# A change to a kernel

A Trainium2 kernel in raw Bass. Each change is traced through the code before it is run; then its result is given, and at the end why.

## The inputs

From the reference program:

~~~python
D_MODEL = 1024
BATCH = 1
SEQ = 1024
DEPTH = 1
DEC_BATCH = 1
DEC_SEQ = 32
PAST_LEN = 128
CHUNK = 64
PLE_DIM = 256
MIX_WIDTH = D_MODEL
CONV_CH = MIX_WIDTH // 2
POOL_CH = MIX_WIDTH - CONV_CH
CONV_K = 31
POOL_WINDOWS = (2, 4, 8, 16)
N_POOL_GROUPS = len(POOL_WINDOWS)
POOL_GROUP = POOL_CH // N_POOL_GROUPS
POOL_HIST = max(POOL_WINDOWS) - 1
IN_COLS = 2 * CONV_CH + POOL_CH
N_EXPERT_GROUPS = 4
EXPERTS_PER_GROUP = 8
N_EXPERTS = N_EXPERT_GROUPS * EXPERTS_PER_GROUP
TOP_K = 2
D_EXPERT = D_MODEL // 2
DISPATCH_BLOCK = 128
EPS = 1e-6
kernel_name = "hybrid_conv_pool_hmoe_stream_step"
~~~

The reference program's inputs, by name, type and shape:

~~~text
x_prompt: float32 [1, 1024, 1024]
x_sample: float32 [1, 32, 1024]
state_conv: float32 [1, 1, 30, 512]
state_pool: float32 [1, 1, 15, 512]
p_prompt: float32 [1, 1, 1024, 256]
p_sample: float32 [1, 1, 32, 256]
g_mix: float32 [1, 1024]
w_in: float32 [1, 1024, 1536]
w_dw: float32 [1, 31, 512]
b_dw: float32 [1, 512]
g_conv_ln: float32 [1, 512]
b_conv_ln: float32 [1, 512]
w_pw: float32 [1, 512, 512]
b_pw: float32 [1, 512]
w_pool: float32 [1, 4, 128, 128]
pool_scale: float32 [1, 512]
w_out: float32 [1, 1024, 1024]
g_ffn: float32 [1, 1024]
w_route_group: float32 [1, 1024, 4]
b_route_group: float32 [1, 4]
w_route_expert: float32 [1, 1024, 32]
b_route_expert: float32 [1, 32]
w_exp_gate: float32 [1, 32, 1024, 512]
w_exp_up: float32 [1, 32, 1024, 512]
w_exp_down: float32 [1, 32, 512, 1024]
g_ple: float32 [1, 1024]
w_ple_gate: float32 [1, 1024, 1024]
b_ple_gate: float32 [1, 1024]
w_ple_proj: float32 [1, 256, 1024]
g_final: float32 [1024]
~~~

## The kernel

This version passes the check below. Parts that the changes do not touch are left out, as marked.

~~~python
from contextlib import ExitStack
import concourse.bass as bass
from concourse import mybir
F32, F32R = mybir.dt.float32, mybir.dt.float32r
BF16, I32 = mybir.dt.bfloat16, mybir.dt.int32
ACT, ALU, AX = mybir.ActivationFunctionType, mybir.AluOpType, mybir.AxisListType
P = 128
D, SEQ, DEC, CH = 1024, 1024, 32, 512
PLE, TAPS, POOL_HIST, POOL_GROUPS = 256, 31, 15, 4
CONV_HIST = TAPS - 1
GROUPS, PER_GROUP, D_EXP = 4, 8, 512
EXPERTS = GROUPS * PER_GROUP
EPS = 1e-6
KD = D // P
KE = D_EXP // P
KC = CH // P
GAP = 32
SAMPLE = SEQ + GAP
TILES = (SAMPLE + DEC + P - 1) // P
ROWS = TILES * P
COLS = SAMPLE + DEC
CHUNKS = 3
CHUNK_AT = (0, 384, 640, COLS)
assert GAP >= CONV_HIST
P_BDW, P_GLN, P_BLN, P_BPW, P_SCALE = TAPS, TAPS + 1, TAPS + 2, TAPS + 3, TAPS + 4
P_CHIST = TAPS + 5
P_PHIST = P_CHIST + CONV_HIST
P_ALL = P_PHIST + POOL_HIST
BLOCK, SIDES = 64, P // 64
QUAD = 32
QUARTERS, TURNS = P // QUAD, BLOCK // QUAD
MAX_BLOCKS = (SEQ + DEC + BLOCK - 1) // BLOCK
MAX_EXTRA = 2 * (SEQ + DEC) // BLOCK
ITEMS = EXPERTS + MAX_EXTRA
PIECE = 2048
SLOTS = 3
FIXED = 3
assert FIXED == QUARTERS - 1
LINE = 8
LINES = -(-ITEMS // LINE)
FIRST = 1 << 22
NEAREST = 1.5 * BLOCK * 2 ** 23
LATE = 4
def matmul3(pe, out, x_hi, x_lo, w_hi, w_lo, start, stop):
    pe.matmul(out, x_hi, w_hi, start=start, stop=False)
    pe.matmul(out, x_hi, w_lo, start=False, stop=False)
    return pe.matmul(out, x_lo, w_hi, start=False, stop=stop)
GU, DOWN = (0, 1, 2, 3), (4, 5)
PIECES = GU + DOWN
LANDED = (16,) * len(PIECES)
USED_AT = (0, 0, 1, 1, 2, 3)
def piece_from(eng, S, s, dst, e, loaded):
    if s in GU:
# ... lines 54 to 61 stand in the diff
        eng.wait_ge(S.raw_loaded[s], (n - 1) * LANDED[s])
    if type(n) is not int:
        eng.sem_inc(S.waits_met, 1)
    if type(n) is not int or n >= 3:
        eng.wait_ge(S.w_ready[s], n - 1)
    if type(n) is not int:
        eng.sem_inc(S.waits_met, 1)
    piece_from(eng, S, s, S.raw[:, slot, s, :], e, S.raw_loaded[s])
def copy_piece(eng, S, n, s, items):
    eng.wait_ge(S.raw_loaded[s], n * LANDED[s])
    eng.wait_ge(S.w_used[USED_AT[s]], items)
    raw = S.raw[:, bass.ds((n + 1) % 2, 1), s, :]
    copy = eng.copy if s in (0, 2, 4) else eng.tensor_copy
    copy(S.work[s][:, :], raw).then_inc(S.w_ready[s], 1)
def gather_tokens(pool, S, i):
    if type(i) is int and i == 0:
        ids = [S.item_tokens[:, g, 0:1] for g in range(TURNS)]
    else:
        pool.tensor_copy(S.ids[:, :], S.item_tokens[:, :, bass.ds(i, 1)].rearrange("p g o -> p (g o)")).then_inc(S.ids_ready, 1)
        pool.wait_ge(S.ids_ready, i)
        pool.sem_inc(S.waits_met, 1)
        ids = [S.ids[:, g:g + 1] for g in range(TURNS)]
    for g in range(TURNS):
        pool.indirect_dma_start(out=S.x_tokens[:, g, :], out_offset=None,
                                in_=S.h2_rows.rearrange("t (q n) -> (t q) n", q=QUARTERS),
                                in_offset=bass.IndirectOffsetOnAxis(ap=ids[g], axis=0)).then_inc(S.x_gathered, 16)
def gate_lo(dve, S, s):
    dve.tensor_tensor(S.ple_lo[s][:, :], S.raw[:, 1, s, :], S.ple_hi[s][:, :].bitcast(F32), ALU.subtract).then_inc(S.ple_split, 1)
def gather_y(pool, S, t):
    for k, (dst, got) in enumerate(((S.room[0:2], S.y1_in), (S.room[2:4], S.y2_in))):
        pool.indirect_dma_start(out=dst[t % 2], out_offset=None, in_=S.y_rows[:, :],
                                in_offset=bass.IndirectOffsetOnAxis(ap=S.out_row[:, k, t:t + 1], axis=0)).then_inc(got[t % 2], 16)
def late_project(pe, S, t, ps, halves=(0, 1)):
    pe.wait_ge(S.proj_w_loaded, 32)
    for h in halves:
        for k in range(PLE // P):
            half = slice(h * 512, (h + 1) * 512)
            last = pe.matmul(ps[:, half], S.p_late[:, t - LATE, k, :], S.late_w[:, k, half], start=(k == 0), stop=(k == PLE // P - 1))
    if halves[-1] == 1:
        last.then_inc(S.late_projected, 1)
def late_leave(act, S, t, ps):
    act.wait_ge(S.late_projected, t - LATE + 1)
    act.activation(S.late_rows[t - LATE], ps, ACT.Copy).then_inc(S.late_left, 1)
# ... lines 105 to 124 left out
def next_tap(count, of):
    for v, n in enumerate(of):
# ... lines 127 to 129 left out
def front(nc, S, i):
    A_PAD, U_PAD = CONV_HIST, POOL_HIST
    x_prompt, x_sample = i["x_prompt"], i["x_sample"]
    chunk = [slice(CHUNK_AT[n], CHUNK_AT[n + 1]) for n in range(CHUNKS)]
    width = [CHUNK_AT[n + 1] - CHUNK_AT[n] for n in range(CHUNKS)]
    part = [slice(ts[0] * P, min((ts[-1] + 1) * P, COLS)) for ts in GROUP_TILES]
    part_width = [s.stop - s.start for s in part]
    rows_of = [min(P, COLS - t * P) for t in range(TILES)]
    half = lambda h: slice(h * HALF, (h + 1) * HALF)
    with ExitStack() as ctx:
        sb = lambda n, s, d=F32, at=ctx: at.enter_context(nc.sbuf_tensor(n, s, d))
        sem = lambda n: S.stack.enter_context(nc.semaphore(n))
# ... lines 142 to 145 left out
        S.rstd_ffn = rstd2
# ... lines 147 to 153 left out
        with ExitStack() as first:
            h_hi, h_lo = sb("h_hi", [P, KD, COLS], F32R, first), sb("h_lo", [P, KD, COLS], F32R, first)
            w_raw, w_hi, w_lo = {}, {}, {}
            for s in PARTS:
                w_raw[s] = sb(f"w_in_raw_{s}", [P, KD, P], F32, first)
                w_hi[s] = sb(f"w_in_hi_{s}", [P, KD, P], F32R, first)
                w_lo[s] = sb(f"w_in_lo_{s}", [P, KD, P], F32R, first)
            sig = [sb(f"sigmoid_gate{n}", [P, width[n]], F32, first) for n in range(CHUNKS)]
            u_ext = sb("u_ext", [P, U_PAD + COLS], F32, first)
            sums = [sb(f"window_sum{j}", [P, U_PAD + COLS], F32, first) for j in range(2)]
            inv, count = sb("window_by_count", [P, POOL_GROUPS, 16], F32, first), sb("count", [P, 16], F32, first)
            rows = sb("param_rows", [P_ALL, CH], F32, first)
            tail = sb("state_tail", [P, KC, 90], F32, first)
# ... lines 167 to 195 left out
        x_loaded = [sem(f"x_loaded{j}") for j in range(3)]
        gain_loaded, par_loaded, const_set = sem("gain_loaded"), sem("par_loaded"), sem("const_set")
        squared, mean_ready, rstd_ready = S.squared[0], S.mean_ready[0], S.rstd_ready[0]
        norm_ready, turned, hi_ready, lo_ready = sem("norm_ready"), S.turned, S.hi_ready, S.lo_ready
        side_turned, side_left = sem("side_turned"), sem("side_left")
        w_loaded, w_hi_ready, w_split, z_ready = (
            {s: sem(f"{n}_{s}") for s in PARTS} for n in ("w_in_loaded", "w_in_hi_ready", "w_in_split", "z_ready"))
        inv_step = sem("inv_step")
        sig_ready, a_ready, a_whole, tail_read = S.sig_ready, sem("a_ready"), sem("a_whole"), sem("tail_read")
        conv_step, conv_done = sem("conv_step"), sem("conv_done")
        product_ready, product_added, taps_left = sem("product_ready"), sem("product_added"), sem("taps_left")
        u_left, u_whole, window_step, pool_done = sem("u_left"), sem("u_whole"), sem("window_step"), sem("pool_done")
        wo_loaded, wo_hi_ready, wo_split = [sem(f"w_out_loaded{h}") for h in range(2)], sem("w_out_hi_ready"), sem("w_out_split")
        mean_sum, centred, sq_ready, var_sum = sem("mean_sum"), sem("centred"), sem("sq_ready"), sem("var_sum")
        var_ready, ln_ready, diag_ready, bc_ready, scaled = (sem(n) for n in (
            "var_ready", "ln_rstd_ready", "diag_ready", "rstd_broadcast", "scaled"))
        c_ready, o_ready, o_hi_ready, o_left = sem("c_ready"), sem("o_product"), sem("o_hi_ready"), sem("o_left")
        out_ready, added, x2_loaded = sem("out_product"), sem("added"), S.x2_loaded
        row_loaded = sem("row_loaded")
        squared2, mean2, rstd2_ready, h2_ready = S.squared[1], S.mean_ready[1], S.rstd_ready[1], sem("h2_ready")
        h2_turned, h2t_ready = sem("h2_turned"), sem("h2t_ready")
        x2_stored, h2_stored = [sem(f"x2_stored{j}") for j in range(3)], [sem(f"h2_stored{j}") for j in range(2)]
        S.x2_stored, S.h2_stored = x2_stored, h2_stored
        last_ready, last_turned, last_left = sem("last_rows_ready"), sem("last_rows_turned"), sem("last_rows_left")
        taps_of = [(c, slice(0, SPLIT)) for c in range(KC)] + [(c, slice(SPLIT, COLS)) for c in range(KC)]
        with nc.Block(no_gpsimd_drain=True) as block:
            @block.sync
            def _(sp):
# ... lines 224 to 246 left out
                for at, part in ((0, i["w_dw"][0]), (P_BDW, i["b_dw"]), (P_GLN, i["g_conv_ln"]), (P_BLN, i["b_conv_ln"]),
                                 (P_BPW, i["b_pw"]), (P_SCALE, i["pool_scale"]), (P_CHIST, i["state_conv"][0, 0]),
                                 (P_PHIST, i["state_pool"][0, 0])):
                    sp.dma_start(rows[at:at + part.shape[0], :], part).then_inc(par_loaded, 16)
# ... lines 251 to 262 left out
                with sp.Fori(EXPERTS * BLOCK // P, ITEMS * BLOCK // P) as e:
                    sp.dma_start(S.y_rows[bass.ds(e * P, P), :].rearrange("p (j n) -> p j n", n=P),
                                 S.zero[:, :].unsqueeze(1).to_broadcast([P, KD, P])).then_inc(S.y_cleared, 16)
                rest = ITEMS * BLOCK % P
                sp.dma_start(S.y_rows[ITEMS * BLOCK - rest:ITEMS * BLOCK, :].rearrange("p (j n) -> p j n", n=P),
# ... lines 268 to 313 left out
                for t in range(TILES):
# ... lines 315 to 320 left out
                    if t == TILES - 2:
                        sp.wait_ge(S.state_stored, 4 * 16)
                        sp.wait_ge(o_left, BLOCKS * PARTED)
                        for s in PIECES:
                            load_piece(sp, S, s, 1, 0, slice(1, 2))
# ... lines 326 to 329 left out
            def _(pool):
                pool.memset(S.ident[:, :], 0.0).then_inc(const_set, 1)
                pool.wait_ge(const_set, 1)
                pool.affine_select(out=S.ident[:, :], in_=S.ident[:, :], compare_op=ALU.not_equal, fill=1.0,
# ... lines 334 to 357 left out
                def add_taps(count):
                    for _ in range(count):
# ... lines 360 to 362 left out
                        of = lambda q: product[q % 2][:, 0:cols.stop - cols.start]
# ... lines 364 to 367 left out
                        elif j == 0:
# ... lines 369 to 371 left out
                            pool.tensor_tensor(out, of(0), of(1), ALU.add).then_inc(product_added, 1)
                        else:
                            pool.wait_ge(product_ready, TAPS_BEFORE[v] + j + 2)
                            pool.wait_ge(product_added, ADDS_BEFORE[v] + j)
                            pool.tensor_tensor(out, out, of(j + 1), ALU.add).then_inc(product_added, 1)
# ... lines 377 to 414 left out
            def _(act):
# ... lines 416 to 420 left out
                def take_hi(t, j):
                    n, q = rows_of[t], 2 * t + j
                    act.wait_ge(turned, q + 1)
                    act.activation(h_hi[:, j * KH:(j + 1) * KH, t * P:t * P + n],
                                   turn_bank[q % 3][:, :].rearrange("p (k n) -> p k n", n=P)[:, :, 0:n], ACT.Copy)\
                       .then_inc(hi_ready, 1)
                def par_leave():
                    act.wait_ge(side_turned, 1)
                    act.activation(S.par[:, :, :], taps_bank[:, 0:KC * P_ALL].rearrange("p (k n) -> p k n", n=P_ALL), ACT.Copy)\
# ... lines 430 to 432 left out
                def split_w(c, s):
# ... lines 434 to 436 left out
                    act.activation(w_hi[s][:, :, :], w_raw[s][:, :, :], ACT.Copy).then_inc(w_hi_ready[s], 1)
# ... lines 438 to 443 left out
                def us(c, n):
# ... lines 445 to 448 left out
                    act.activation(u_ext[:, U_PAD + CHUNK_AT[n]:U_PAD + CHUNK_AT[n + 1]], u_bank[n][:, 0:width[n]],
                                   ACT.Copy).then_inc(u_left, 1)
                def u_tail(c):
                    act.wait_ge(u_left, (c + 1) * CHUNKS)
                    act.activation(u_ext[:, SAMPLE:SAMPLE + POOL_HIST], S.par[:, c, P_PHIST:P_ALL], ACT.Copy).then_inc(u_whole, 1)
                    act.activation(tail[:, c, 2 * CONV_HIST:2 * CONV_HIST + POOL_HIST], u_ext[:, SEQ:SEQ + POOL_HIST], ACT.Copy)
                    act.activation(tail[:, c, 2 * CONV_HIST + POOL_HIST:90], u_ext[:, SAMPLE + DEC:SAMPLE + DEC + POOL_HIST],
                                   ACT.Copy).then_inc(tail_read, 1)
                made = [0]
                def products(count):
                    for _ in range(count):
# ... lines 460 to 470 left out
                        act.activation(product[j % 2][:, 0:cols.stop - cols.start], a_ext[c][:, cols.start + k:cols.stop + k], ACT.Copy,
                                       scale=S.par[:, c, k:k + 1]).then_inc(product_ready, 1)
                        made[0] += 1
                def a_tail(c):
                    act.wait_ge(a_whole, c + 1)
                    a = a_ext[c]
                    act.activation(tail[:, c, 0:CONV_HIST], a[:, SEQ:SEQ + CONV_HIST], ACT.Copy)
                    act.activation(tail[:, c, CONV_HIST:2 * CONV_HIST], a[:, SAMPLE + DEC:SAMPLE + DEC + CONV_HIST],
                                   ACT.Copy).then_inc(tail_read, 1)
                def w_out_hi(j):
# ... lines 481 to 485 left out
                    act.activation(wo_hi[:, k:k + KH, half(h)], wo_raw[h][:, k:k + KH, :], ACT.Copy).then_inc(wo_hi_ready, 1)
# ... lines 487 to 496 left out
                def o_to_hi(m, first, last):
                    if m == 1 and first == 0:
                        act.wait_ge(wo_split, 2)
                    if m >= 2 and first == 0:
                        act.wait_ge(out_ready, 2 * (GROUP_TILES[m - 2][-1] + 1))
                    for n in range(first, last):
                        b, q = BLOCK_ORDER[n], m * BLOCKS + n
                        act.wait_ge(o_ready, q + 1)
                        of = o_hi[m % 2][:, (b + KC) % KD, 0:part_width[m]]
                        if b < KC:
                            act.activation(of, o_bank[q % 2][:, 0:part_width[m]], ACT.Copy,
                                           scale=S.par[:, b, P_SCALE:P_SCALE + 1]).then_inc(o_hi_ready, 1)
                        else:
                            act.activation(of, o_bank[q % 2][:, 0:part_width[m]], ACT.Identity,
# ... lines 511 to 517 left out
                def h2t_leave(t, j):
# ... lines 519 to 521 left out
                    act.activation(h2_t[:, j * KH:(j + 1) * KH, :], h2t_bank[:, :].rearrange("p (k n) -> p k n", n=P), ACT.Copy)\
                       .then_inc(h2t_ready, 1)
                def last_leave(j):
                    act.wait_ge(last_turned, j + 1)
                    act.wait_ge(out_ready, 2 * GROUP_TILES[4][0])
                    act.activation(last_t[:, j * KH:(j + 1) * KH, :], last_bank[j].rearrange("p (k n) -> p k n", n=P), ACT.Copy)\
                       .then_inc(last_left, 1)
                def side_leave():
                    act.wait_ge(side_turned, 2)
                    act.activation(state_rows, h2t_bank[0:90, :], ACT.Copy).then_inc(side_left, 1)
# ... lines 532 to 745 left out
            def _(dve):
# ... lines 747 to 755 left out
                def take_lo(t, j):
                    n, q = rows_of[t], 2 * t + j
                    dve.wait_ge(hi_ready, q + 1)
                    at = (slice(None), slice(j * KH, (j + 1) * KH), slice(t * P, t * P + n))
# ... lines 760 to 775 left out
                def taps(count):
                    for _ in range(count):
# ... lines 778 to 781 left out
                        src, w = a_ext[c][:, cols.start + k:cols.stop + k], S.par[:, c, k:k + 1]
                        base = STEPS_BEFORE[v]
                        if k == 0:
# ... lines 785 to 790 left out
                            dve.tensor_scalar(acc, src, w, S.par[:, c, P_BDW:P_BDW + 1], ALU.mult, ALU.add).then_inc(conv_step, 1)
                        else:
                            dve.wait_ge(conv_step, base + k)
                            last = k == VEC_TAPS[v] - 1
                            dve.scalar_tensor_tensor(conv[:, c, cols] if last else acc, src, w, acc, ALU.mult, ALU.add)\
# ... lines 796 to 798 left out
                def window(c, e):
# ... lines 800 to 803 left out
                    src = u_ext if e == 0 else sums[(e - 1) % 2]
                    if e <= c:
                        d = 1 << e
                        first = 2 * d - 1
                        dve.tensor_tensor(sums[e % 2][:, first:], src[:, first:], src[:, first - d:U_PAD + COLS - d], ALU.add)\
# ... lines 809 to 811 left out
                    dve.tensor_tensor(src[:, U_PAD:U_PAD + 16], src[:, U_PAD:U_PAD + 16], inv[:, c, :], ALU.mult)\
# ... lines 813 to 815 left out
                    dve.scalar_tensor_tensor(pooled[:, c, :], src[:, U_PAD:], 1.0 / (2 << c), u_ext[:, U_PAD:],
# ... lines 817 to 832 left out
                def diagonals(m):
# ... lines 834 to 836 left out
                    for j, t in enumerate(GROUP_TILES[m]):
                        n = rows_of[t]
                        dve.tensor_scalar(diag[j][0:n, 0:n], S.ident[0:n, 0:n], ln_rstd[0:n, t:t + 1], None, ALU.mult)\
# ... lines 840 to 1111 left out
            def _(pe):
                def turn(t):
                    n = rows_of[t]
                    pe.wait_ge(norm_ready, t + 1)
                    for j in range(2):
# ... lines 1117 to 1119 left out
                        for k in range(j * KH, (j + 1) * KH):
                            at = (k % KH) * P
                            last = pe.transpose(turn_bank[q % 3][:, at:at + n], xn[t % DEEP][0:n, k * P:(k + 1) * P],
                                                S.ident[0:n, 0:n])
# ... lines 1124 to 1147 left out
                def par_turn():
                    pe.wait_ge(par_loaded, 8 * 16)
                    for c in range(KC):
                        last = pe.transpose(taps_bank[:, c * P_ALL:(c + 1) * P_ALL], rows[:, c * P:(c + 1) * P], S.ident[0:P_ALL, 0:P_ALL])
                    last.then_inc(side_turned, 1)
                turn(0)
                turn(1)
                turn(2)
                z_products(0, "g", 0)
                turn(3)
                turn(4)
                z_products(0, "a", 0)
                z_products(0, "g", 1)
                turn(5)
                turn(6)
                par_turn()
                z_products(0, "a", 1)
                turn(7)
                turn(8)
# ... lines 1167 to 1187 left out
                def side_turn():
                    pe.wait_ge(tail_read, 2 * KC)
                    pe.wait_ge(u_left, KC * CHUNKS)
                    for c in range(KC):
                        last = pe.transpose(h2t_bank[0:90, c * P:(c + 1) * P], tail[:, c, :], S.ident[:, :])
# ... lines 1193 to 1218 left out
                def o_products(m, first, last_of):
                    w = part_width[m]
                    for n in range(first, last_of):
# ... lines 1222 to 1236 left out
                def out_products(t, h, ks=range(KD)):
# ... lines 1238 to 1244 left out
                    for k in ks:
                        of = slice(j * P, j * P + n)
                        last = matmul3(pe, out_bank[h][0:n, :], o_hi[m % 2][:, k, of], o_lo[m % 2][:, k, of],
# ... lines 1248 to 1250 left out
                def turn2(t, j):
# ... lines 1252 to 1255 left out
                    for k in range(KH):
                        at = (j * KH + k) * P
                        last = pe.transpose(h2t_bank[:, k * P:(k + 1) * P], h2[t % 2][:, at:at + P], S.ident[:, :])
# ... lines 1259 to 1264 left out
                def last_turn(j):
# ... lines 1266 to 1271 left out
                    for k in range(KH):
                        at = (j * KH + k) * P
                        last = pe.transpose(last_bank[j][:, k * P:(k + 1) * P], last_rows[:, at:at + P], S.ident[:, :])
# ... lines 1275 to 1364 left out
def tables(sb):
# ... lines 1366 to 1375 left out
    t.experts, t.lanes = (sb(name, [P, n // LINE, 2 * T, LINE], BF16) for name, n in (("experts_by_row", E), ("lanes_by_row", BLOCK)))
    t.numbers = sb("numbers_by_row", [P, LINES, 2 * T, LINE], BF16)
    return t
def routing_tables(pool, S):
# ... lines 1380 to 1384 left out
    iota(t.limit[:, :], [[BLOCK, MAX_BLOCKS - 1]], BLOCK, 0)
    iota(t.own_lane[:, :], [[0, 1]], 0, BLOCK)
# ... lines 1387 to 1394 left out
    pool.memset(t.valid_by_block[:, :, :], float(BLOCK))
# ... lines 1396 to 1398 left out
    pool.memset(t.sums[:, 2 * E:], float(BLOCK))
# ... lines 1400 to 1402 left out
    for e in range(FIXED):
        pool.memset(t.tie_row[:, e:e + 1], float(FIRST >> e))
        quarter = QUARTERS - 1 - e
        pool.affine_select(out=t.own_quarter[:, :], in_=t.own_quarter[:, :], compare_op=ALU.is_ge, fill=float(quarter - 1),
                           base=-quarter * QUAD, pattern=[[0, 1]], channel_multiplier=1)
# ... lines 1408 to 1412 left out
    for rows in (t.valid, t.valid_by_block):
        pool.affine_select(out=rows[:, :, T - 1], in_=rows[:, :, T - 1], compare_op=ALU.is_ge, fill=0.0,
                           base=-GAP, pattern=[[0, 2]], channel_multiplier=1).then_inc(made, 1)
    pool.wait_ge(made, 3 + FIXED)
    for rows in (t.valid, t.valid_by_block):
        pool.affine_select(out=rows[:, :, T - 1], in_=rows[:, :, T - 1], compare_op=ALU.is_ge, fill=0.0,
# ... lines 1419 to 1421 left out
    iota(t.lanes[:, :, :, :], by_line(BLOCK // LINE, -1), 0, 0)
    iota(t.numbers[:, :, :, :], by_line(LINES, BLOCK), BLOCK, 0)
def routing(nc, S):
    T, E, G, C8 = TILES, EXPERTS, GROUPS, PER_GROUP
    with ExitStack() as ctx:
        sb = lambda n, s, d=F32: ctx.enter_context(nc.sbuf_tensor(n, s, d))
        sem = lambda n: S.stack.enter_context(nc.semaphore(n))
# ... lines 1429 to 1432 left out
        at_row = sb("at_row", [P, BLOCK // LINE, 2 * T, LINE], BF16)
        row_parts = [sb(f"row_token_part{j}", [P, 2 * T, BLOCK], BF16) for j in range(2)]
# ... lines 1435 to 1451 left out
        item_list, tokens_low = flat[0:BLOCK, 0:ITEMS], flat[:, P:P + TURNS * ITEMS].rearrange("p (g i) -> p g i", g=TURNS)
# ... lines 1453 to 1463 left out
        ps_ids = ps_rank[:, :, :, :].rearrange("p b t j -> p (b t j)")[:, 0:TURNS * ITEMS].rearrange("p (g i) -> p g i", g=TURNS)
# ... lines 1465 to 1469 left out
        p_turned, p_left, projected, proj_left = sem("p_turned"), sem("p_left"), sem("projected"), sem("proj_left")
        proj_stored = S.proj_stored
        exp_ready = sem("exp_ready")
        chain, to_exp, to_rank, ranked = sem("route_chain"), sem("to_exp"), sem("to_rank"), sem("ranked")
        to_place, placed, quarters_set = sem("to_place"), sem("placed"), sem("quarters_set")
        bc = lambda ap, shape: ap.to_broadcast(shape)
        with nc.Block(no_gpsimd_drain=True) as block:
            @block.sync
            def _(sp):
# ... lines 1479 to 1481 left out
                for s in PIECES:
                    piece_from(sp, S, s, S.work[s], slice(0, 1), S.first_loaded[s // DOWN[0]])
# ... lines 1484 to 1486 left out
                sp.wait_ge(S.y_cleared, 16 * (ITEMS * BLOCK // P - EXPERTS * BLOCK // P) + 16)
            @block.gpsimd
            def _(pool):
                for g in range(TURNS):
                    copied = pool.tensor_copy(quarters[:, g, :].rearrange("p (q b) -> p q b", b=QUAD),
                                              S.ident[:, g * QUAD:(g + 1) * QUAD].unsqueeze(1).to_broadcast([P, QUARTERS, QUAD]))
# ... lines 1493 to 1497 left out
            def _(act):
                def leave_p(t):
# ... lines 1500 to 1503 left out
                    act.activation(out, ps_pt[t % 2][:, :, :], ACT.Copy).then_inc(p_left, 1)
                def leave_proj(t, halves=(0, 1)):
                    if t >= SLOTS:
                        act.wait_ge(proj_stored[t % SLOTS], t // SLOTS * 16)
                    for h in halves:
                        half = slice(h * 512, (h + 1) * 512)
                        act.wait_ge(projected, 2 * t + h + 1)
                        act.activation(proj_out[t % SLOTS][:, half], ps_proj[:, half], ACT.Copy).then_inc(proj_left, 1)
# ... lines 1512 to 1528 left out
            def _(pe):
                def turn_p(t):
# ... lines 1531 to 1536 left out
                    for k in range(KP):
                        last = pe.transpose(ps_pt[t % 2][:, k, :], p_rows[:, t, k * P:(k + 1) * P], S.ident[:, :])
                    last.then_inc(p_turned, 1)
                def project(t, h, ks=range(KP)):
# ... lines 1541 to 1544 left out
                    for k in ks:
                        half = slice(h * 512, (h + 1) * 512)
# ... lines 1547 to 1562 left out
                def list_tokens(j):
                    for a in range(2 * T):
                        last = pe.matmul(ps_items[0:BLOCK, :], row_parts[j][:, a, :], at_item[:, :, a, :],
# ... lines 1566 to 1597 left out
                pe.matmul(flat_tot[:, 0:ITEMS + 1], owners[:, :], S.ident[:, 0:ITEMS + 1], start=True, stop=True).then_inc(placed, 1)
                pe.wait_ge(to_place, 4)
                pe.wait_ge(quarters_set, 1)
                for g in range(TURNS):
                    last = pe.matmul(ps_ids[:, g, :], quarters[0:BLOCK, g, :], item_list[:, :], start=True, stop=True)
# ... lines 1603 to 1609 left out
            def _(dve):
# ... lines 1611 to 1659 left out
                ts(order_diag[0:E, :], S.ident[0:E, 0:E], order[0:E, :], None, ALU.mult)
# ... lines 1661 to 1666 left out
                ts(tab.sums[0:E, 0:E], ps_order, order[0:E, :], float(BLOCK), ALU.is_gt, ALU.mult)
                dve.sem_inc(to_rank, 1)
                ts(tab.sums[0:E, E:2 * E], ps_order, order[0:E, :], float(BLOCK), ALU.is_ge, ALU.mult)
# ... lines 1670 to 1676 left out
                ts(nearest[:, :], slot[:, :], 0.5 - BLOCK / 2, NEAREST, ALU.add, ALU.add)
# ... lines 1678 to 1681 left out
                tt(at_row[:, :, :, :], tab.lanes[:, :, :, :], of_lines(row[:, :, :], BLOCK // LINE), ALU.is_equal)
                ts(lines_of(row_parts[0][:, :, :]), at_row[:, :, :, :], tab.own_ids[:, :], None, ALU.mult)
                tt(at_item[:, :, :, :], tab.numbers[:, :, :, :], of_lines(item[:, :, :], LINES), ALU.is_equal)
                dve.sem_inc(to_place, 1)
                tt(lines_of(row_parts[1][:, :, :]), at_row[:, :, :, :], of_lines(tab.tile_ids[:, :, :], BLOCK // LINE), ALU.mult)
                dve.sem_inc(to_place, 1)
                dve.wait_ge(ranked, 4)
                ends, total = ps_ends[:, 0:E], ps_ends[:, E:E + 1]
                ts(ended[:, :], ends, tab.own_lane[:, :], None, ALU.is_le)
                ts(n1[:, :], total, 1.0 / BLOCK, -1.0, ALU.mult, ALU.add)
                red(owner[:, :], ended[:, :], ALU.add)
                step(dve.tensor_copy(owners[:, :], bc(owner[:, :], [P, P])))
                dve.sem_inc(to_place, 1)
                dve.wait_ge(placed, 1)
                step(dve.tensor_copy(item_list[:, :], ps_items[0:BLOCK, 0:ITEMS]))
                dve.sem_inc(to_place, 1)
                step(dve.tensor_copy(S.last_item[:, :], n1[:, :]))
                tt(out_rows[:, :], slot[:, :], kept[:, :, :].rearrange("p k t -> p (k t)"), ALU.add)
                dve.wait_ge(placed, 3)
                ts(tokens_low[:, :, :], ps_ids, tab.own_quarter[:, :], None, ALU.add)
                step(dve.tensor_copy(S.item_tokens[:, :, :], tokens_low[:, :, :]))
                dve.sem_inc(S.tokens_ready, 1)
                step(dve.tensor_copy(S.out_row[:, :, :].rearrange("p k t -> p (k t)"), out_rows[:, :]))
                dve.wait_ge(ranked, 5)
                step(dve.tensor_copy(S.expert_at[:, :], ps_expert))
                step(dve.tensor_copy(S.item_expert[:, :], flat_tot[:, 0:ITEMS + 1]))
                dve.wait_ge(exp_ready, 2)
                red(gw[:, :], g4[:, :, :], ALU.add)
                step(dve.reciprocal(gw[:, :], gw[:, :]))
                ts(best[:, :], m2[:, :], 1.0, None, ALU.add)
                step(dve.reciprocal(best[:, :], best[:, :]))
                tt(S.gate[:, 0, :], best[:, :], gw[:, :], ALU.mult)
                tt(S.gate[:, 1, :], S.gate[:, 0, :], m2[:, :], ALU.mult)
def experts(nc, S, ple_gate, ple_proj, gains):
    with ExitStack() as ctx:
        sb = lambda n, s, d=F32: ctx.enter_context(nc.sbuf_tensor(n, s, d))
        sem = lambda n: S.stack.enter_context(nc.semaphore(n))
        work, w_ready, w_used = S.work, S.w_ready, S.w_used
# ... lines 1720 to 1735 stand in the diff
        side = [slice(j * BLOCK, (j + 1) * BLOCK) for j in range(SIDES)]
        share = lambda width, j: slice(j * width // SIDES, (j + 1) * width // SIDES)
        with nc.Block(no_gpsimd_drain=True) as block:
            @block.sync
            def _(sp):
                for s in PIECES:
                    load_piece(sp, S, s, 2, 1, slice(2, 3))
                sp.dma_start(S.late_w[:, :, :], ple_proj).then_inc(S.proj_w_loaded, 16)
                def load_set(n, slot):
                    e = sp.value_load(S.expert_at[0:1, bass.ds(n, 1) if type(n) is not int else slice(n, n + 1)],
                                      min_val=0, max_val=EXPERTS - 1)
                    for s in PIECES:
                        load_piece(sp, S, s, n, slot, bass.ds(e, 1))
                half = FIXED + (EXPERTS - FIXED) // 4 * 2
                with sp.Fori(FIXED, half, 2) as n:
                    for odd in range(2):
                        load_set(n + odd, odd)
                for rows, src, loaded in zip((S.g_ple_rows, S.b_ple_rows, S.g_final_rows), gains,
                                             (S.g_ple_loaded, S.ple_rows_loaded, S.ple_rows_loaded)):
                    sp.dma_start(rows[:, :], src.partition_broadcast(P)).then_inc(loaded, 16)
                with sp.Fori(half, EXPERTS - 1, 2) as n:
                    for odd in range(2):
                        load_set(n + odd, odd)
                load_set(EXPERTS - 1, 0)
                for s in range(4):
                    sp.wait_ge(w_ready[s], EXPERTS - 1)
                    sp.wait_ge(S.raw_loaded[s], LANDED[s] * (EXPERTS - 1))
                    sp.dma_start(S.raw[:, 1, s, :].rearrange("p (k n) -> p k n", n=D), ple_gate[:, 2 * s:2 * s + 2, :])\
                      .then_inc(S.raw_loaded[s], 16)
                for s in DOWN:
                    sp.wait_ge(w_ready[s], EXPERTS - 1)
                for j in range(SLOTS):
                    sp.wait_ge(S.proj_stored[j], 16 * len(range(j, LATE, SLOTS)))
                sp.wait_ge(S.x2_stored[2], 16 * (TILES // 3))
                sp.dma_start(S.x2_in[0], S.x2_rows[0:P, :]).then_inc(S.x2_loaded[0], 16)
            @block.gpsimd
            def _(pool):
                n_last = final_of(pool)
                def gather(i):
                    pool.wait_ge(S.x_gathered, i * 16 * TURNS)
                    pool.wait_ge(x_turned, i)
                    pool.sem_inc(S.waits_met, 1)
                    gather_tokens(pool, S, i)
                gather(1)
                with pool.Fori(1, n_last) as i:
                    gather(i + 1)
                pool.wait_ge(S.ple_split, 4)
                pool.wait_ge(y_stored, n_last * 16 * SIDES + 32 * SIDES)
                pool.sem_inc(S.waits_met, 1)
                gather_y(pool, S, 0)
            @block.scalar
            def _(act):
                end = final_of(act)
                def take(now, before, slots, items):
                    with act.If(now != before):
                        for s in slots:
                            copy_piece(act, S, now, s, items)
                def leave_y(i, to=y):
                    act.wait_ge(w_used[USED_AT[DOWN[1]]], i + 1)
                    if to is y:
                        act.wait_ge(y_stored, i * 16 * SIDES + 16 * SIDES)
                    act.activation(to[:, :], ps_y[:, :], ACT.Copy).then_inc(y_left, 1)
                def store_y(i, of=y):
                    act.wait_ge(y_left, i + 2)
                    for j in range(SIDES):
                        act.dma_start(S.y_rows[bass.ds(i * BLOCK, BLOCK), share(D, j)], of[side[j], :])\
                           .then_inc(y_stored, 16)
                def iteration(i, first=False, final=False):
                    e = 0 if first else expert_of(act, i)
                    if not final:
                        later = expert_of(act, i + 1)
                        take(later, e, GU[0:1], i + 1)
                    act.wait_ge(w_used[USED_AT[GU[3]]], i + 1)
                    act.activation(act_g[:, :], ps_gu[:, 0, :], ACT.Silu).then_inc(silu_ready, 1)
                    if not final:
                        take(later, e, GU[2:3], i + 1)
                    if not first:
                        take(e, expert_of(act, i - 1), DOWN[0:1], i)
# ... lines 1814 to 1821 stand in the diff
                    act.wait_ge(S.raw_loaded[s], LANDED[s] * (EXPERTS - 1) + 16)
                    act.wait_ge(w_ready[s], EXPERTS)
                    act.activation(S.ple_hi[s][:, :], S.raw[:, 1, s, :], ACT.Copy).then_inc(S.ple_hi_ready, 1)
                act.sem_inc(y_left, 1)
                act.sem_inc(y_stored, 16 * SIDES)
                iteration(0, first=True)
                with act.Fori(1, end) as i:
                    iteration(i)
                iteration(end, final=True)
                leave_y(end, y_end)
                store_y(end, y_end)
                gate_hi(2)
                late_leave(act, S, LATE, ps_late[1])
                gate_hi(3)
                late_leave(act, S, LATE + 1, ps_late[0])
            @block.vector
            def _(dve):
                end = final_of(dve)
                def take(now, before, slots, items):
                    with dve.If(now != before):
                        for s in slots:
                            copy_piece(dve, S, now, s, items)
                def turn_x(i):
                    dve.wait_ge(x_gathered, i * 16 * TURNS + 16 * TURNS)
# ... lines 1846 to 1862 stand in the diff
                iteration(0, first=True)
                with dve.Fori(1, end) as i:
                    iteration(i)
                iteration(end, final=True)
                for j in range(SLOTS):
                    dve.wait_ge(S.proj_stored[j], 16 * len(range(j, LATE, SLOTS)))
                for n, s in enumerate((0, 1)):
                    dve.wait_ge(S.raw_loaded[s], LANDED[s] * (EXPERTS - 1) + 16)
                    dve.wait_ge(w_ready[s], EXPERTS)
                    dve.tensor_copy(S.ple_hi[s][:, :], S.raw[:, 1, s, :]).then_inc(S.ple_split, 1)
                    dve.wait_ge(S.ple_split, 2 * n + 1)
                    dve.wait_ge(w_ready[DOWN[s]], EXPERTS)
                    gate_lo(dve, S, s)
                for n, s in enumerate((2, 3)):
                    dve.wait_ge(S.ple_hi_ready, n + 1)
                    gate_lo(dve, S, s)
            @block.tensor
            def _(pe):
                end = final_of(pe)
                def gate_up(i, e, first=False):
                    pe.wait_ge(x_turned, i + 1)
                    if not first:
                        pe.wait_ge(hid_ready, i)
                    if first:
                        pe.wait_ge(S.first_loaded[0], sum(LANDED[s] for s in GU))
                    for h in range(2):
                        pair = slice(2 * h, 2 * h + 2)
                        for s in GU[pair]:
                            if first:
                                pe.sem_inc(w_ready[s], 1)
                            else:
                                pe.wait_ge(w_ready[s], e + 1)
                        w = S.weights[:, pair, :].rearrange("p m (c n) -> p m c n", n=D_EXP)
                        for c in range(KD // 2):
                            k = h * (KD // 2) + c
                            for j in range(SIDES):
                                last = pe.matmul(ps_gu[side[j], :, :], x_t[:, k, :], w[:, :, c, share(D_EXP, j)],
                                                 start=(k == 0), stop=(k == KD - 1))
                        last.then_inc(w_used[h], 1)
                def down(i, e):
                    pe.wait_ge(ht_ready, i + 1)
                    pe.wait_ge(y_left, i + 1)
                    for s in DOWN:
# ... lines 1906 to 1933 stand in the diff
                pe.wait_ge(S.late_left, 1)
                late_project(pe, S, LATE + 2, ps_late[1])
def embedding_gate(nc, S, y_prompt, y_sample):
    T, LAST = TILES, TILES - 1
    halves = [slice(0, 512), slice(512, D)]
    whole = [slice(0, D)]
    cols_in = lambda t: halves if t == 0 else whole
    cols_out = lambda t: halves if t == LAST else whole
    n_in = lambda t, j=0: j + 1 if t == 0 else t + 2
    n_out = lambda t, j=0: t + 1 + j
    done_in = lambda t: n_in(t, len(cols_in(t)) - 1)
    done_out = lambda t: n_out(t, len(cols_out(t)) - 1)
    with ExitStack() as ctx:
        sb = lambda n, s, d=F32: ctx.enter_context(nc.sbuf_tensor(n, s, d))
        sem = lambda n: S.stack.enter_context(nc.semaphore(n))
        room = S.room
        x2, y1, y2, x3, h3 = S.x2_in, room[0:2], room[2:4], room[4:7], room[7]
        proj = lambda t: S.proj_in[t % 2] if t < LATE else S.late_rows[t - LATE]
        more = [w[:, h * D:(h + 1) * D] for w in S.work for h in range(2)]
        out, junk, sgm, x4 = more[0:2], more[2:4], more[4], more[5]
        g_rows, b_rows, f_rows = S.g_ple_rows, S.b_ple_rows, S.g_final_rows
        h_hi, h_lo = ([sb(f"{n}{j}", [P, KD, P], F32R) for j in range(2)] for n in ("h3t_hi", "h3t_lo"))
        ss, ms, rstd = (sb(n, [P, 2, T + 1]) for n in ("ss6", "ms6", "rstd6"))
        psum = lambda n, s: ctx.enter_context(nc.psum_tensor(n, s, F32))
        ps_g, ps_h = [psum(f"ps_gate{j}", [P, D]) for j in range(2)], [psum(f"ps_h3t{j}", [P, KD, P]) for j in range(2)]
        ps_last = ps_h[1][:, :, :].rearrange("p k n -> p (k n)")
        y1_in, y2_in, out_stored = S.y1_in, S.y2_in, [sem(f"out_stored{j}") for j in range(2)]
        proj_loaded = S.proj_loaded
        x3_part, x3_ready, h3_ready, gates = (sem(n) for n in ("x3_part", "x3_ready", "h3_ready", "gates_ready"))
        turned, hi_ready, lo_ready, sig_ready = S.turned, S.hi_ready, S.lo_ready, S.sig_ready
        half_tiles, sigmoids = 2 * T, KC * CHUNKS
        squared, mean_ready, rstd_ready, x2_loaded = S.squared, S.mean_ready, S.rstd_ready, S.x2_loaded
        means_so_far = (len(BATCHES), T)
        x2_of = lambda t: 16 * len(range(t % 3, T, 3)) + t // 3 * 16 + 16
        biased, scaled = sem("biased"), sem("scaled6")
        x4_ready, out_ready = sem("x4_ready"), sem("out_ready")
        loads_of = lambda t: t // 2 * 16 + 16
        def weights(part, k, half):
            return part[k // 2][:, (k % 2) * D + half.start:(k % 2) * D + half.stop]
        with nc.Block() as block:
            @block.sync
            def _(sp):
# ... lines 1976 to 1983 left out
                def store(t):
                    for j, cols in enumerate(cols_out(t)):
                        sp.wait_ge(out_ready, n_out(t, j))
                        dst = y_prompt[0, t * P:(t + 1) * P, cols] if t < LAST else y_sample[0, :, cols]
                        rows = slice(0, P) if t < LAST else slice(GAP, GAP + DEC)
                        sp.dma_start(dst, out[t % 2][rows, cols]).then_inc(out_stored[t % 2], 16)
# ... lines 1990 to 2003 left out
            def _(pool):
# ... lines 2005 to 2026 left out
            def _(act):
# ... lines 2028 to 2039 left out
                def to_hi(t):
                    for j, cols in enumerate(cols_in(t)):
                        ks = slice(cols.start // P, cols.stop // P)
# ... lines 2043 to 2045 left out
                        act.activation(h_hi[t % 2][:, ks, :], ps_h[t % 2][:, ks, :], ACT.Copy).then_inc(hi_ready, 1)
# ... lines 2047 to 2067 left out
            def _(dve):
# ... lines 2069 to 2094 left out
                def to_lo(t, j):
                    cols = cols_in(t)[j]
                    ks = slice(cols.start // P, cols.stop // P)
# ... lines 2098 to 2100 left out
                    dve.tensor_tensor(h_lo[t % 2][:, ks, :], ps_h[t % 2][:, ks, :], h_hi[t % 2][:, ks, :].bitcast(F32),
# ... lines 2102 to 2164 left out
            def _(pe):
                def turn_h(t, j):
# ... lines 2167 to 2170 left out
                    for k in range(cols.start // P, cols.stop // P):
                        last = pe.transpose(ps_h[t % 2][:, k, :], h3[:, k * P:(k + 1) * P], S.ident[:, :])
# ... lines 2173 to 2208 left out
def build(nc, i, o):
    S = Shared()
    S.x2_rows = nc.dram_tensor("x2_rows", [ROWS, D], F32).ap()
    S.h2_rows = nc.dram_tensor("h2_rows", [ROWS, D], F32).ap()
    S.proj_rows = nc.dram_tensor("proj_rows", [ROWS, D], F32).ap()
    S.y_rows = nc.dram_tensor("y_rows", [ITEMS * BLOCK, D], F32).ap()
    S.conv_p, S.pool_p, S.conv_s, S.pool_s = o["conv_p"], o["pool_p"], o["conv_s"], o["pool_s"]
    with ExitStack() as whole:
        S.stack = whole
        sb = lambda n, s, d=F32, at=whole: at.enter_context(nc.sbuf_tensor(n, s, d))
        S.ident, S.ones, S.minus_half = sb("ident", [P, P]), sb("ones", [P, P]), sb("minus_half", [P, 4])
        S.zero = sb("zero_rows", [P, P])
        S.route_bias = sb("route_bias", [P, GROUPS + EXPERTS])
        S.mix_w_loaded = whole.enter_context(nc.semaphore("mix_w_loaded"))
        S.p_cleared, S.p_loaded, S.sample_loaded, S.proj_w_loaded = (
            whole.enter_context(nc.semaphore(n)) for n in ("p_cleared", "p_loaded", "p_sample_loaded", "proj_w_loaded"))
        S.waits_met = whole.enter_context(nc.semaphore("waits_met"))
        S.routed = whole.enter_context(nc.semaphore("routed"))
        S.squared, S.mean_ready, S.rstd_ready = (
            [whole.enter_context(nc.semaphore(f"{n}{j}")) for j in range(2)] for n in ("squared", "mean_ready", "rstd_ready"))
        S.turned, S.hi_ready, S.lo_ready, S.sig_ready = (
            whole.enter_context(nc.semaphore(n)) for n in ("turned", "hi_ready", "lo_ready", "sig_ready"))
        S.proj_loaded = [whole.enter_context(nc.semaphore(f"proj_loaded{j}")) for j in range(2)]
        S.x2_loaded = [whole.enter_context(nc.semaphore(f"x2_loaded{j}")) for j in range(3)]
        S.raw_loaded, S.w_ready, S.w_used = (
            [whole.enter_context(nc.semaphore(f"{n}{s}")) for s in range(k)] for n, k in (("raw_loaded", 6), ("w_ready", 6), ("w_used", 4)))
        S.ple_hi_ready, S.ple_split = (whole.enter_context(nc.semaphore(n)) for n in ("ple_hi_ready", "ple_split"))
        S.w_experts = (i["w_exp_gate"], i["w_exp_up"], i["w_exp_down"])
        S.par = sb("par", [P, KC, P_ALL])
# ... lines 2238 to 2242 left out
        S.weights, S.work = weights, [weights[:, s, :] for s in PIECES]
        S.first_loaded = [whole.enter_context(nc.semaphore(f"first_{n}_loaded")) for n in ("gate_up", "down")]
        S.tables_made = whole.enter_context(nc.semaphore("tables_made"))
# ... lines 2246 to 2252 left out
        S.conv, S.pooled = part(COLS, KC), part(COLS, KC)
        S.w_pw, S.w_pool = part(CH, KC), part(P, KC)
        S.state_rows = region[0:90, at[0]:at[0] + CH]
        S.diag = [region[:, at[0] + CH + j * P:at[0] + CH + (j + 1) * P] for j in range(2)]
        assert at[0] + CH + 2 * P <= 6 * PIECE
        S.state_stored, S.y_cleared = (whole.enter_context(nc.semaphore(n)) for n in ("state_stored", "y_cleared"))
        S.room = [region[:, j * D:(j + 1) * D] for j in range(12)]
        S.w_in = i["w_in"][0].rearrange("(k p) n -> p k n", p=P)
        with ExitStack() as routed:
# ... lines 2262 to 2267 left out
            late_room, _ = sb("late_room", [P, 6 * PIECE]), sb("weights_and_tables", [P, 6 * PIECE + 2 * D + 64])
# ... lines 2269 to 2272 left out
            S.item_tokens, S.expert_at = sb("item_tokens", [P, TURNS, ITEMS], I32), sb("expert_at", [P, EXPERTS], I32)
            S.ids, S.x_tokens = sb("token_ids", [P, TURNS], I32), sb("x_tokens", [P, TURNS, D // QUARTERS])
            S.ids_ready, S.tokens_ready, S.x_gathered = (
                whole.enter_context(nc.semaphore(n)) for n in ("ids_ready", "tokens_ready", "x_gathered"))
# ... lines 2277 to 2282 left out
        S.late_w, S.g_final_rows = sb("late_ple_proj", [P, PLE // P, D]), sb("g_final_rows", [P, D])
        S.late_rows = [w[:, h * D:(h + 1) * D] for w in S.work[3:6] for h in range(2)][0:TILES - LATE]
        S.ple_rows_loaded, S.g_ple_loaded = (whole.enter_context(nc.semaphore(n)) for n in ("ple_rows_loaded", "g_ple_loaded"))
        S.y1_in, S.y2_in = ([whole.enter_context(nc.semaphore(f"{n}{j}")) for j in range(2)] for n in ("y1_gathered", "y2_gathered"))
# ... lines 2287 to 2303 left out
~~~

## The check

Each version is built for the chip and then run in the instruction-level simulator with its race detector on. The run must end, and the outputs must be finite and agree with the reference within bounds. A version can fail by a data race, a semaphore race, a deadlock, NaN or inf, wrong values, a read of memory that it has not written, or a refusal by the build. The simulator fills memory that was never written with NaN and refuses most reads of bytes that still belong to an earlier tile.

## Change 1, to the kernel above

~~~diff
--- before.py
+++ after.py
@@ -54,8 +54,8 @@
         h, m = divmod(s, 2)
         src = S.w_experts[m][0, e, :, :].rearrange("o (p h c) n -> p (o h) (c n)", p=P, h=2)[:, h, :]
     else:
-        first = 2 * P * (s - DOWN[0])
-        src = S.w_experts[2][0, e, first:first + 2 * P, :].rearrange("o (p k) n -> p (o k n)", p=P)
+        m = s - DOWN[0]
+        src = S.w_experts[2][0, e, :, :].rearrange("o (p m k) n -> p (o m) (k n)", p=P, m=2)[:, m, :]
     eng.dma_start(dst, src).then_inc(loaded, 16)
 def load_piece(eng, S, s, n, slot, e):
     if type(n) is not int or n >= 2:
@@ -1720,16 +1720,16 @@
         x = S.x_tokens
         x_t = sb("x_turned", [P, KD, BLOCK])
         act_g, hid = sb("act_gate", [P, D_EXP // SIDES]), sb("hidden", [P, D_EXP // SIDES])
-        h_t = sb("h_turned", [P, KE // SIDES, P])
+        h_t = sb("h_turned", [P, KE, BLOCK])
         y, y_end = sb("y_tile", [P, D // SIDES]), sb("y_tile_end", [P, D // SIDES])
         psum = lambda n, s: ctx.enter_context(nc.psum_tensor(n, s, F32))
         ps_gu = psum("ps_gate_up", [P, 2, D_EXP // SIDES])
-        ps_h, ps_y = psum("ps_h", [P, KE, P])[:, 0:KE // SIDES, :], psum("ps_y", [P, D // SIDES])
+        ps_y = psum("ps_y", [P, D // SIDES])
         ps_late = [psum(f"ps_late{j}", [P, D])[:, :] for j in range(2)]
         S.ps_late = ps_late[1]
         x_gathered = S.x_gathered
         x_turned = sem("x_turned")
-        silu_ready, hid_ready, hid_turned, ht_ready = (sem(n) for n in ("silu_ready", "hid_ready", "hid_turned", "ht_ready"))
+        silu_ready, hid_ready, ht_ready = (sem(n) for n in ("silu_ready", "hid_ready", "ht_ready"))
         y_left, y_stored = sem("y_left"), sem("y_stored")
         final_of = lambda eng: eng.value_load(S.last_item[0:1, 0:1], min_val=EXPERTS - 1, max_val=ITEMS - 1)
         expert_of = lambda eng, i: eng.value_load(S.item_expert[0:1, bass.ds(i, 1)], min_val=0, max_val=EXPERTS - 1)
@@ -1814,8 +1814,6 @@
                         leave_y(i - 1)
                         if not final:
                             store_y(i - 1)
-                    act.wait_ge(hid_turned, i + 1)
-                    act.activation(h_t[:, :, :], ps_h[:, :, :], ACT.Copy).then_inc(ht_ready, 1)
                     if final:
                         store_y(i - 1)
                 def gate_hi(s):
@@ -1846,17 +1844,28 @@
                     for g in range(TURNS):
                         turn = dve.transpose(x_t[:, :, g * QUAD:(g + 1) * QUAD], x[:, g, :].rearrange("p (e c) -> p c e", c=KD))
                     turn.then_inc(x_turned, 1)
+                def turn_hid(i, first):
+                    if not first:
+                        dve.wait_ge(w_used[USED_AT[DOWN[1]]], i)
+                    dve.wait_ge(hid_ready, i + 1)
+                    quarter = lambda j, b: slice((SIDES * j + b) * QUAD, (SIDES * j + b + 1) * QUAD)
+                    for j, b, a in ((j, b, a) for j in range(SIDES) for b in range(TURNS) for a in range(SIDES)):
+                        of = hid[quarter(j, b), a * KE * QUAD:(a + 1) * KE * QUAD].rearrange("p (c r) -> p c r", c=KE)
+                        turn = dve.transpose(h_t[quarter(j, a), :, b * QUAD:(b + 1) * QUAD], of)
+                    turn.then_inc(ht_ready, 1)
                 def iteration(i, first=False, final=False):
                     e = 0 if first else expert_of(dve, i)
                     if not final:
                         later = expert_of(dve, i + 1)
                         take(later, e, GU[1:2], i + 1)
                     dve.wait_ge(silu_ready, i + 1)
-                    dve.tensor_tensor(hid[:, :].rearrange("p (c n) -> p c n", c=2), ps_gu[:, 1, :].rearrange("p (n c) -> p c n", c=2),
-                                      act_g[:, :].rearrange("p (n c) -> p c n", c=2), ALU.mult).then_inc(hid_ready, 1)
+                    rows = lambda ap: ap.rearrange("p (a r c) -> p a c r", a=SIDES, c=KE)
+                    dve.tensor_tensor(hid[:, :].rearrange("p (a c r) -> p a c r", a=SIDES, c=KE), rows(ps_gu[:, 1, :]),
+                                      rows(act_g[:, :]), ALU.mult).then_inc(hid_ready, 1)
                     if not final:
                         turn_x(i + 1)
                         take(later, e, GU[3:4], i + 1)
+                    turn_hid(i, first)
                     if not first:
                         take(e, expert_of(dve, i - 1), DOWN[1:2], i)
                 turn_x(0)
@@ -1906,28 +1915,19 @@
                         pe.wait_ge(w_ready[s], e + 1)
                         for k in range(2 * (s - DOWN[0]), 2 * (s - DOWN[0]) + 2):
                             w = work[s].rearrange("p (k n) -> p k n", k=2)[:, k % 2, :]
-                            of, c = divmod(k, KE // SIDES)
                             for j in range(SIDES):
-                                last = pe.matmul(ps_y[side[j], :], h_t[:, c, side[of]], w[:, share(D, j)],
+                                last = pe.matmul(ps_y[side[j], :], h_t[:, k, :], w[:, share(D, j)],
                                                  start=(k == 0), stop=(k == KE - 1))
                         last.then_inc(w_used[USED_AT[s]], 1)
-                def turn_hid(i):
-                    pe.wait_ge(hid_ready, i + 1)
-                    for k in range(KE // SIDES):
-                        last = pe.transpose(ps_h[:, k, :], hid[:, k * P:(k + 1) * P], S.ident[:, :])
-                    last.then_inc(hid_turned, 1)
                 gate_up(0, 0, first=True)
-                turn_hid(0)
                 pe.wait_ge(S.first_loaded[1], sum(LANDED[s] for s in DOWN))
                 for s in DOWN:
                     pe.sem_inc(w_ready[s], 1)
                 with pe.Fori(1, end) as i:
                     gate_up(i, expert_of(pe, i))
                     down(i - 1, expert_of(pe, i - 1))
-                    turn_hid(i)
                 gate_up(end, EXPERTS - 1)
                 down(end - 1, expert_of(pe, end - 1))
-                turn_hid(end)
                 down(end, EXPERTS - 1)
                 late_project(pe, S, LATE, ps_late[1])
                 late_project(pe, S, LATE + 1, ps_late[0])
~~~

### Trace

1. The diff, in order.
 - `piece_from`, DOWN branch: piece m of expert e now reads rows by `(p m k)`.
 - Allocations in `experts`: `h_t` becomes [P, KE, BLOCK], PSUM `ps_h` goes, and semaphore `hid_turned` goes.
 - ACT `iteration`: the wait on `hid_turned` and the copy into `h_t` go.
 - DVE: new `turn_hid` with 8 transposes, a new column order of `hid`, and `ht_ready` incremented here.
 - PE: `down` takes `h_t[:, k, :]`; `turn_hid` and its three calls go.

2. Weight rows. Does the new view cover the 512 rows once, in the right shape? With p=128, m=2, k=2 the row is 4p + 2m + kk. `[:, m, :]` is [128, 2048] with 8 KiB contiguous runs, the same destination size as before. The first set (into `S.work[s]`) and all later sets go through the same `piece_from`. In `down`, k = 2(s-4) + kk, so weight chunk k holds row 4p + k. `h_t[p, k, t]` must therefore be hidden unit 4p + k of token t.

3. Index check of `hid`. Partition 64j + t holds units 256j + n. `rows` splits n = 128a + 4r + c and stores it at column 128a + 32c + r. The unit is 4(64j + 32a + r) + c, so p = 64j + 32a + r and k = c. Trip j=1, b=0, a=1: the source is partitions 64..95 (tokens 0..31) and columns 128..255, viewed [32, 4, 32]; the destination is partitions 96..127, tokens 0..31. Row r=5, c=2 gives p=101, k=2, unit 406 = 256 + 128 + 20 + 2. This agrees. The 8 calls fill 4 quarters by 2 token halves, which is all of `h_t`, so nothing is left unwritten.

4. Operands. The multiply has three free dims [2, 4, 32] per operand, as the three-pattern layout allows, and only `ps_gu` comes from PSUM. The transposes read one SBUF tensor of 32 partitions in 32×32 blocks, which is the block size the Trainium skill gives in its VectorE page. `turn_x` already uses a [P, c, 32] input and a destination row stride of 64. Source and destination quadrants differ when a ≠ b; the page's hang clause needs two SBUF tensor inputs, which a transpose lacks. The Trainium skill does not say that a transpose must keep its quadrant. The matmul takes lhsT [128, 64] and rhs [128, 512] into 512 fp32 columns, one bank. `h_t` stays at 1 KiB per partition.

5. RAW on `hid` and `h_t`. The multiply increments `hid_ready` to i+1 and `turn_hid` waits `hid_ready >= i + 1`, so the same-engine read is covered. The last of 8 transposes increments `ht_ready`; VectorE is strict FIFO, and `turn_x` signals its last transpose in the same way. PE waits `ht_ready >= i + 1`.

6. WAR on `h_t`. Can item i overwrite what `down(i-1)` still reads? `dve.wait_ge(w_used[USED_AT[DOWN[1]]], i)` is `w_used[3] >= i`, incremented once per `down` by its last s=5 matmul. At i=0 there is no earlier reader. At i=1 it needs `down(0)`; at i=end it needs `down(end-1)`. Closed.

7. WAR on `hid`. The multiply of item i follows the transposes of item i-1 on the same engine. `silu_ready` implies only `gate_up(i)`, which waits `hid_ready >= i`, not `ht_ready`. The order is DVE program order: a read stream followed by a later write stream on a FIFO engine. The stale cases measured are read-after-write, so this order holds in the machine.

8. Deadlock. DVE item i: the multiply needs `gate_up(i)`, then `turn_x(i+1)`, then a wait for `down(i-1)`. PE runs `gate_up(i)`, then `down(i-1)`, which needs `ht_ready >= i` (DVE trip i-1), `y_left >= i` (seed 1 plus leaves 0..i-2, done in ACT trip i-1), and the DOWN pieces of item i-1 (copied in ACT and DVE trips i-1). None depends on DVE's present wait. First trip: `gate_up(0)`, multiply, `turn_hid(0)`; PE goes to `gate_up(1)`, whose x comes from `turn_x(1)` ahead of `turn_hid(0)`. Last: `gate_up(end)`, `down(end-1)`, DVE turns, `down(end)`. No cycle.

9. What did ACT's removed wait also guard? `act_g` at i+1 is guarded through `gate_up(i+1)`, which waits `hid_ready >= i+1`, after DVE's read. `y` is guarded by `y_stored`, and `ps_y` by `y_left` and `w_used[3]`. DOWN[0] copies wait `w_used[2] >= i`. `late_rows` over work pieces come after `leave_y(end)`. Nothing is lost.

10. PSUM placement. If tensors are placed in order, `ps_gu`, `ps_h`, `ps_y` took banks 0, 1, 2 and `ps_late` 3-4 and 5-6. Now `ps_y` is bank 1 and `ps_late` 2-3 and 4-5. `late_project(pe, S, LATE + 2, ps_late[1])` ends the block, and no `late_leave` of that tile stands there, so `S.ps_late` lives into `embedding_gate`. There `ps_h[0]` takes banks 4-5 and `ps_h[1]` takes 6-7. Before, the live tile overlapped the second half of `ps_h[0]` and the first half of `ps_h[1]`; now it overlaps all of `ps_h[0]`.

11. Does `turn_h(0, 0)` into bank 4 wait for the leave of tile LATE+2? Its waits, and the ACT lines that take `S.ps_late`, are left out. Printed lines do show that tile 0's y rows are gathered at the end of the expert block, and tile 0 of the gate likely needs them before `h3` exists. No printed line shows an unordered access, so this stays a risk rather than a finding.

12. Weighing. Layout, shapes, semaphore counts and progress all close. The riskiest new access is the transpose write into `h_t` against `down(i-1)`, closed by `dve.wait_ge(w_used[USED_AT[DOWN[1]]], i)`. What remains is the shifted `S.ps_late` bank against unseen waits, and the same-engine WAR on `hid`; either would appear as a data race. The forecast is a pass.

Verdict before the run: it passes the check (chance of passing: 72 in 100).

### Result

The version failed with a data race.

~~~text
RaceCondition: Single-core race (core 0)
WRITE(hidden) without proper synchronization with prior op READ(hidden) which is DVE instruction #421, but this WRITE is only synchronized with DVE instructions through #420.
Prior Instruction I-5093 : DVE StreamTranspose wait:S[hid_ready]>=1 out=[dt.float32@h_turned_set:[[256, 32], [64, 4], [1, 32]]] in=[dt.float32@hidden_set:[[256, 32], [1, 128]]] 
Current Instruction I-5156 : DVE TensorTensor wait:S[silu_ready]>=R[DVE_tmp_5120] out=[dt.float32@hidden_set:[[256, 128], [1, 256]]] in=[dt.float32@ps_gate_up_set+256:[[512, 128], [128, 2], [1, 4], [4, 32]], dt.float32@act_gate_set:[[256, 128], [128, 2], [1, 4], [4, 32]]] op=AluOpType.mult  update:S[hid_ready]++1
~~~

## Trying a fix

Steps 7 and 12 name this fault, but program order does not suffice: I-5156, the multiply into `hid`, knows DVE only through #420, while I-5093, the first `turn_hid` transpose, is #421. `silu_ready` reaches no `hid` transpose. The multiply must wait `ht_ready >= i`, which the last of eight transposes raises.

~~~diff
--- before.py
+++ after.py
@@ -1859,4 +1859,6 @@
                         later = expert_of(dve, i + 1)
                         take(later, e, GU[1:2], i + 1)
+                    if not first:
+                        dve.wait_ge(ht_ready, i)
                     dve.wait_ge(silu_ready, i + 1)
                     rows = lambda ap: ap.rearrange("p (a r c) -> p a c r", a=SIDES, c=KE)
~~~

Before item i's multiply, `ht_ready >= i` covers the eight transposes of item i-1. They stand earlier on the same engine and depend on nothing after this wait, so no cycle forms. The next increment of `ht_ready` follows the wait in DVE order, so the count does not race. The shifted bank of `S.ps_late` against left-out waits remains the main risk of a second fault; a pass is more likely. Chance of passing: 82 in 100.

The patched version failed with a data race.

~~~text
PsumBankConflict: PSUM bank conflict (core 0): PE WRITE(ps_h3t0) and the earlier Activation READ(ps_late1) both use PSUM bank 4, partitions 0-31, and nothing orders them: the earlier instruction is Activation instruction #598 and engine PE is only synchronized with Activation instructions through #597. Two engines may not access one 2048-byte PSUM bank within the same 32-partition quadrant at the same time, reads included and whether or not their bytes overlap (here partitions 0-127 on Activation and 0-127 on PE): the bank is one single-ported RAM per partition and the hardware does not arbitrate. On trn2 the NEFF runs to completion and NRT reports TRAINIUM_NC_ERROR_TYPE_PSUM_COLLISION (NRT_EXEC_COMPLETED_WITH_ERR, code 1004), a colliding read can return corrupted data and a colliding Activation or DVE write is mostly dropped; measured for every pairing of a PE write, an Activation read or write and a DVE read or write in one block, clean across quadrants and across banks. Order the two with a semaphore wait, or put them on different banks. (neuron-cc's scheduler fences such pairs, i
~~~

### A second try, on top of the first

The `hid` race no longer shows; a second fault that it hid does. PE writes `ps_h3t0` in bank 4 after Activation #598 reads `ps_late1` there, with PE synchronized only through #597. The message is cut after "(neuron-cc's scheduler fences such pairs". Steps 10 and 11 saw this risk. Banks in order: `ps_gu` 0, `ps_y` 1, `ps_late` 2-3 and 4-5; `ps_g` takes 0-3, so `ps_h[0]` starts at bank 4. With the `ps_h` of the old code, `ps_late[1]` had 5-6, clear of that first half. Dropping its bank set this off. The reader and the PE waits are left out, so #598 is likely the leave of tile LATE+2. A repair must move `ps_late[1]` off bank 4; keeping `ps_h`'s bank reserved before `ps_y` restores every placement.

~~~diff
--- before.py
+++ after.py
@@ -1725,5 +1725,5 @@
         psum = lambda n, s: ctx.enter_context(nc.psum_tensor(n, s, F32))
         ps_gu = psum("ps_gate_up", [P, 2, D_EXP // SIDES])
-        ps_y = psum("ps_y", [P, D // SIDES])
+        _, ps_y = psum("ps_h", [P, KE, P]), psum("ps_y", [P, D // SIDES])
         ps_late = [psum(f"ps_late{j}", [P, D])[:, :] for j in range(2)]
         S.ps_late = ps_late[1]
~~~

One reserved bank puts `ps_y` in bank 2 and `ps_late` in 3-4 and 5-6, as in the version that passed, so the first half of `ps_h[0]` in bank 4 no longer meets `ps_late[1]`. The total is seven of eight banks. The second half still shares bank 5, which the unpatched kernel had ordered by waits that the change did not touch. What remains is a later value error, such as the new row order; steps 2 and 3 hold. Chance of passing: 90 in 100.

The patched version passed the check.

The run confirms both hunks together, in the simulator and not on a chip. The second run had the wait alone and met no `hid` race; the reserved bank alone was not run. The patch removes both faults that the check reported and keeps the change's layout. It gives up the PSUM bank that the change had freed. "ordered by waits that the change did not touch" is a guess at left-out lines. "A repair must move `ps_late[1]` off bank 4" is too strong, since the message also allows a semaphore wait between the two accesses. "`silu_ready` reaches no `hid` transpose" holds for the transposes of item i-1 only: through `down(i-2)`, which waits `ht_ready >= i - 1` and precedes `gate_up(i)` on PE, it reaches those of item i-2.

## Why change 1 failed

The first rule comes from the message: in the check, DVE order alone does not order a write after a read. Before the change PE read `hid`, and `gate_up(i)` followed those transposes in PE order, so the Silu's signal proved them done. In hardware this pair is probably harmless, by inference from FIFO order, so the first hunk probably quiets only the check. The second rule: two engines sharing a bank and quadrant need an order, which the chip does not supply.

The trace in hindsight. Step 7 found the exact pair and closed it without a wait: "a read stream followed by a later write stream on a FIFO engine". It judged the machine alone and named no wait that the race detector could count, and it took the lack of a measured write-after-read case as proof. The step had itself noted that `silu_ready` reaches back only to `hid_ready`, not `ht_ready`; that was the missing edge. The code around it waits between dependent DVE operations, for example `dve.wait_ge(conv_step, base + k)`.

Step 9 asked only what ACT's removed wait guarded. It missed that this wait itself guarded the reuse of `hid`: ACT waited for `hid_turned >= i` before the Silu of item i, so `silu_ready` proved PE's reads done. It also never listed what the removed PE `turn_hid` guarded, which was the same reuse, so "Nothing is lost" is false. Step 12 then ranked the pair as a mere risk.

The bank arithmetic of step 10 recounts correctly, and the second run shows that its shift is a fault of its own. Step 11 left it as "a risk rather than a finding", since the waits are left out. Keeping the freed bank reserved would have removed the question; the patched version does so.

To carry over. When a buffer is rewritten, also by the engine that read it last, trace the rewrite's wait back to an increment raised by the last read or by work that completes after it; between compute instructions such as these two, an increment before that read, with no explicit drain between, leaves the checker a race, even on one engine. When a PSUM tensor is added, removed or resized, recheck which tensors come to share banks with one that is still live, and whether a wait orders the engines that use them.
